# A change to a kernel

A Trainium2 kernel in raw Bass for eight cores. Each change is traced through the code before it is run; then its result is given, and at the end why.

## The inputs

From the reference program:

~~~python
D_MODEL = 1024
BATCH = 2
SEQ = 8192
DEPTH = 1
HEAD_DIM = 64
N_Q_HEADS = D_MODEL // HEAD_DIM
N_KV_HEADS = N_Q_HEADS // 8
GROUP = N_Q_HEADS // N_KV_HEADS
WINDOW = 128
BLOCK = 128
ATTN_WIDTH = N_Q_HEADS * HEAD_DIM
KV_WIDTH = N_KV_HEADS * HEAD_DIM
CONV_WIDTH = D_MODEL
CONV_K = 3
N_BRANCH = 2
D_FF = -(-8 * D_MODEL // (3 * 256)) * 256
IN_WIDTH = ATTN_WIDTH + 2 * KV_WIDTH + 3 * CONV_WIDTH + N_BRANCH * D_MODEL
N_MOD = 6
EPS = 1e-6
kernel_name = "hybrid_swa_sink_shortconv_gated_merge_adaln_block"
def setup_inputs(seed: int = 0) -> dict:
    key = jax.random.key(seed)
    ks = jax.random.split(key, 16)
    f32 = jnp.float32
    nrm = lambda k, shape, s: jax.random.normal(k, shape, f32) * s
    return {
        "x": nrm(ks[0], (BATCH, SEQ, D_MODEL), 1.0),
        "c": nrm(ks[1], (BATCH, D_MODEL), 1.0),
        "w_ada": nrm(ks[2], (DEPTH, D_MODEL, N_MOD * D_MODEL), D_MODEL ** -0.5),
        "b_ada": nrm(ks[3], (DEPTH, N_MOD * D_MODEL), 0.02),
        "g_mix": 1.0 + nrm(ks[4], (DEPTH, D_MODEL), 0.02),
        "w_in": nrm(ks[5], (DEPTH, D_MODEL, IN_WIDTH), D_MODEL ** -0.5),
        "b_in": nrm(ks[6], (DEPTH, IN_WIDTH), 0.02),
        "sinks": nrm(ks[7], (DEPTH, N_Q_HEADS), 0.5),
        "conv_w": nrm(ks[8], (DEPTH, CONV_K, CONV_WIDTH), CONV_K ** -0.5),
        "w_out": nrm(ks[9], (DEPTH, D_MODEL, D_MODEL), D_MODEL ** -0.5),
        "g_ffn": 1.0 + nrm(ks[10], (DEPTH, D_MODEL), 0.02),
        "w_ffn_in": nrm(ks[11], (DEPTH, D_MODEL, 2 * D_FF), D_MODEL ** -0.5),
        "w_ffn_out": nrm(ks[12], (DEPTH, D_FF, D_MODEL), D_FF ** -0.5),
        "g_final": 1.0 + nrm(ks[13], (D_MODEL,), 0.02),
    }
~~~

## The kernel

This version passes the check below. Parts that the changes do not touch are left out, as marked.

~~~python
import contextlib
import numpy as np
import concourse.bass as bass
import concourse.mybir as mybir
from concourse.bass_utils import run_bass_kernel_spmd
F32 = mybir.dt.float32
BF16 = mybir.dt.bfloat16
AF = mybir.ActivationFunctionType
ALU = mybir.AluOpType
AX = mybir.AxisListType
D = 1024
NT = 2048
NTH = NT + 128
DFF = 2816
NFC = 22
FGROUPS = [list(range(0, 8)), list(range(8, 15)), list(range(15, 22))]
NZ = 50
EPS = 1e-6
NCORES = 8
CW = 410
NCST = 163
class Op:
    __slots__ = ("eng", "fns", "deps", "cost", "prio", "dma", "nbytes", "idx", "sem", "value", "need",
                 "start", "end", "clock", "left", "users", "lat")
class Prog:
    ENGS = ("pe", "act", "dve", "pool", "sp")
    WINDOW = 0.25
    def __init__(self):
        self.ops = []
        self.segs = {}
        self.prio = 0.0
        self.sem_prev = {}
    def _touch(self, space, lo, hi):
        segs = self.segs.setdefault(space, [])
        out = []
        i = 0
        n = len(segs)
        a, b = 0, n
        while a < b:
            m = (a + b) // 2
            if segs[m][1] <= lo:
                a = m + 1
            else:
                b = m
        i = a
        pos = lo
        new = []
        j = i
        while j < n and segs[j][0] < hi:
            s = segs[j]
            if s[0] > pos:
                g = [pos, s[0], None, []]
                new.append(g)
                out.append(g)
                pos = s[0]
            if s[0] < pos:
                new.append([s[0], pos, s[2], list(s[3])])
                s = [pos, s[1], s[2], s[3]]
            if s[1] > hi:
                mid = [s[0], hi, s[2], list(s[3])]
                new.append(mid)
                out.append(mid)
                new.append([hi, s[1], s[2], s[3]])
                pos = hi
            else:
                new.append(s)
                out.append(s)
                pos = s[1]
            j += 1
        if pos < hi:
            g = [pos, hi, None, []]
            new.append(g)
            out.append(g)
        segs[i:j] = new
        return out
    def op(self, eng, fns, reads=(), writes=(), cost=0.3, dma=None, nbytes=0, prio=None, after=(), lat=0.0):
        o = Op()
        o.eng, o.cost, o.dma, o.nbytes, o.lat = eng, cost, dma, nbytes, lat
        o.fns = fns if isinstance(fns, list) else [fns]
        o.idx = len(self.ops)
        o.prio = self.prio if prio is None else prio
        o.deps = {}
        o.need = False
        for iv in reads:
            for s in self._touch(*iv):
                if s[2] is not None:
                    o.deps[s[2].idx] = "raw"
                s[3].append(o)
        for iv in writes:
            for s in self._touch(*iv):
                if s[2] is not None:
                    o.deps.setdefault(s[2].idx, "waw")
                for rd in s[3]:
                    if rd is not o:
                        o.deps.setdefault(rd.idx, "war")
                s[2] = o
                s[3] = []
        for p in after:
            o.deps.setdefault(p.idx, "raw")
        if dma is not None:
            if dma in self.sem_prev:
                o.deps[self.sem_prev[dma].idx] = "raw"
            self.sem_prev[dma] = o
        o.deps.pop(o.idx, None)
        self.ops.append(o)
        return o
    def schedule(self):
        ops = self.ops
        for o in ops:
            o.users = []
        for o in ops:
            o.left = len(o.deps)
            for d in o.deps:
                ops[d].users.append(o)
# ... lines 115 to 123 left out
        while done < len(ops):
# ... lines 125 to 151 left out
            else:
                o.end = free[e]
            done += 1
            for u in o.users:
                kind = u.deps[o.idx]
                if u.eng == e and o.dma is None:
                    r = o.end if (e == "pe" or kind == "war") else o.end + 0.06
                else:
                    r = o.end + (0.25 if e == "pe" else 0.12)
                u.value = None
                if u.left == len(u.deps):
                    u.start = 0.0
                u.start = max(u.start, r)
                u.left -= 1
                if u.left == 0:
                    ready[u.eng].append(u)
        self.order = order
        return order
    def link(self):
        ops = self.ops
        for o in ops:
            for d, kind in o.deps.items():
                p = ops[d]
                if p.dma is None and o.dma is None and p.eng == o.eng and (p.eng == "pe" or kind == "war"):
                    continue
                p.need = True
# ... lines 178 to 193 left out
        total = len(ops)
# ... lines 195 to 225 left out
        self.waits = waits
    def replay(self, eng, engine, sems):
        for o in self.order[eng]:
            for s, v in self.waits[o.idx].items():
                engine.wait_ge(sems[s], v)
            ins = None
            for fn in o.fns:
                ins = fn(engine)
            if o.dma is not None:
                ins.then_inc(sems[o.dma], 16)
            elif o.need:
                ins.then_inc(sems[eng], 1)
class Buf:
    def __init__(self, nc, name, offset, n, dt):
        self.t = nc.alloc_sbuf_tensor_at(name, [128, n], dt, offset=offset)
        self.at, self.n = offset, n
        self.es = 4 if dt == F32 else 2
    def __getitem__(self, ab):
        a, b = ab
        return self.t[:, a:b]
    def iv(self, a=0, b=None):
        b = self.n if b is None else b
        return ("s", self.at + a * self.es, self.at + b * self.es)
def act_us(n, ptr=1):
    return 0.17 + 0.09 * ptr + n * 0.000833
def dve_us(n, rate=1.0, psum=False):
    return (0.21 if psum else 0.17) + n * 0.00104 / rate
def pool_us(n):
    return 0.15 + n * 0.0023
MM = 0.2158
def build_program():
    nc = bass.Bass("TRN2", target_bir_lowering=False)
    P = Prog()
    def din(name, shape):
        return nc.dram_tensor(name, list(shape), F32, kind="ExternalInput").ap()
    xt_d = din("xt", [4, 128, 4096])
# ... lines 262 to 270 left out
    mscr_d = nc.dram_tensor("mscr", [4, 4, 1024], F32, kind="Internal").ap()
    out_d = nc.dram_tensor("out", [4, 128, 4096], F32, kind="ExternalOutput").ap()
    base = 16512
    A_X = base
    A_H = A_X + 65536
    A_MG = A_H + 34816
    A_K = A_MG + 32768
    A_V = A_K + 4352
    A_WS = A_V + 4352
    A_AT = A_WS + 16384
    A_C = A_AT + 48384
    def buf(name, at, n, dt):
        return Buf(nc, name, at, n, dt)
    X = buf("xres", A_X, 16384, F32)
    H = buf("h", A_H, 8 * NTH, BF16)
    MG = buf("mg", A_MG, 16384, BF16)
    KT = buf("kT", A_K, NTH, BF16)
    VS = buf("vS", A_V, NTH, BF16)
    WS = buf("ws", A_WS, 8192, BF16)
    QT = buf("qT", A_AT, 2048, BF16)
    U = buf("u", A_AT + 4096, 2052, F32)
    CV = buf("cv", A_AT + 12320, 2048, F32)
    TA = buf("ta", A_AT + 20512, 2048, F32)
    CX = buf("cx", A_AT + 28704, 820, F32)
    TG = buf("tg", A_AT + 32000, 1024, F32)
    RD = buf("rden", A_AT + 36096, 512, F32)
    NR = buf("nrm", A_AT + 38144, 768, F32)
    PT = buf("pT", A_AT + 41216, 3072, BF16)
    VT = buf("vT", A_AT + 47360, 512, BF16)
    XH = buf("xh", A_AT, 1024, F32)
    XN0 = buf("xn0", A_AT + 12320, 4096, BF16)
    XNH = buf("xnH", A_AT + 20512, 1024, BF16)
    XN = buf("xn", A_MG + 4096, 4096, BF16)
    WA = [buf("wadaA", A_MG, 8192, BF16), buf("wadaB", A_MG + 16384, 8192, BF16)]
    MROW = buf("mrow", A_MG + 12288, 1024, F32)
    FS = buf("fws", A_AT + 12320, 8192, BF16)
    SQ = buf("sq", A_AT + 28704, 1536, F32)
    ACC = buf("acc", A_AT, 1024, F32)
    RS = buf("rs", A_AT + 4096, 2048, F32)
    SG = buf("sg", A_AT + 41216, 1536, BF16)
    FO = buf("fwo", A_WS, 8192, BF16)
    F2 = buf("fws2", A_K, 4096, BF16)
    F3 = buf("fws3", A_AT + 34848, 2048, BF16)
    at = A_C
    places = {}
    for name, n, dt in (("cst", NCST, F32), ("mask", 896, BF16), ("onesf", 128, F32), ("onesb", 64, BF16),
                        ("scf", 8, F32), ("scb", 8, BF16), ("screp", 256, BF16), ("esink", 8, F32), ("hb", NZ, F32),
                        ("modc", 48, F32), ("a1", 8, F32), ("a2", 8, F32), ("ga1", 8, F32), ("eps", 1, F32),
# ... lines 319 to 322 left out
    CST, MASK, ONESF, ONESB = places["cst"], places["mask"], places["onesf"], places["onesb"]
    SCF, SCB, SCREP, ESINK, HB = places["scf"], places["scb"], places["screp"], places["esink"], places["hb"]
    MODC, A1, A2, GA1, EPSC, MC4 = places["modc"], places["a1"], places["a2"], places["ga1"], places["eps"], places["mc4"]
    SS, RSTD, IDENT = places["ss"], places["rstd"], places["ident"]
    O_C, O_BADA, O_GMIX, O_GFFN, O_GFIN, O_BIN, O_SINK, O_CONV, O_FLAG = 0, 8, 56, 64, 72, 80, 130, 138, 162
    def cst(o, n=1):
        return CST[o, o + n]
    cst_iv = CST.iv()
    es = contextlib.ExitStack()
    with es:
        psum = es.enter_context(nc.psum_tensor("psum", [128, 4096], F32))
        def bank(b, n=1):
            return psum[:, b * 512:(b + n) * 512]
        def pv_(b, n=1):
            return ("p", b, b + n)
        banks = [0, 1, 2, 3]
        rot = [0]
        def nb():
            rot[0] += 1
            return banks[rot[0] % len(banks)]
        def h_iv(col, n):
            return [H.iv(k * NTH + col, k * NTH + col + n) for k in range(8)]
        def hk(k, col, n):
            return H[k * NTH + col, k * NTH + col + n]
        h3 = H.t[:].rearrange("p (k t) -> p k t", k=8)
        P.prio = 0
        P.op("sp", lambda e: e.dma_start(out=CST.t[:], in_=cst_d), writes=[cst_iv], dma="d_cst", cost=0.1, nbytes=83000)
        P.op("pool", lambda e: e.dma_start(out=IDENT.t[:], in_=msk_d[:, 896:1024]), writes=[IDENT.iv()], dma="d_id", cost=0.6, nbytes=65536)
        def load_x(tt, src, after=()):
            last = None
            for q in range(2):
                a = tt * 4096 + q * 2048
                last = P.op("sp", lambda e, a=a, q=q: e.dma_start(out=X[a, a + 2048], in_=src[tt, :, q * 2048:(q + 1) * 2048]),
                     writes=[X.iv(a, a + 2048)], dma=f"d_x{tt}{q}", cost=0.1, nbytes=1048576, after=after)
            return last
        load_x(0, xtok_d)
        P.op("sp", lambda e: e.dma_start(out=XH.t[:], in_=xhalo_d), writes=[XH.iv()], dma="d_xh", cost=0.1, nbytes=524288)
        def load_wada(v, st, parts=4, after=()):
            w = 8192 // parts
            out = []
            for q in range(parts):
                out.append(P.op("pool", lambda e, q=q: e.dma_start(out=st[q * w, (q + 1) * w], in_=wada_d[v, :, q * w:(q + 1) * w]),
                                writes=[st.iv(q * w, (q + 1) * w)], dma=f"d_wa{st.at}_{q}", cost=0.7, nbytes=4194304 // parts, after=after))
            return out
        load_wada(1, WA[0])
        wa_parts = load_wada(0, WA[1])
        zsrc = {}
        for zi in range(NZ):
            zsrc[zi] = (win_d, zi)
        for co in range(8):
            zsrc[NZ + co] = (wout_d, co)
        zloaded = set()
        def load_z(zi, after=()):
            if zi in zloaded or zi not in zsrc:
                return
# ... lines 378 to 390 left out
        load_x(3, xtok_d, after=(x2,))
        P.op("dve", lambda e: e.memset(EPSC.t[:], EPS), writes=[EPSC.iv()], cost=0.1)
        P.op("dve", lambda e: e.memset(ONESF.t[:], 1.0), writes=[ONESF.iv()], cost=0.2)
        P.op("dve", lambda e: e.memset(ONESB.t[:], 1.0), writes=[ONESB.iv()], cost=0.2)
        P.op("act", lambda e: e.activation(out=SCF.t[:], in_=cst(O_C, 8), func=AF.Silu), reads=[cst_iv], writes=[SCF.iv()], cost=1.5)
        P.op("dve", lambda e: e.tensor_copy(out=SCB.t[:], in_=SCF.t[:]), reads=[SCF.iv()], writes=[SCB.iv()], cost=0.17)
        P.op("dve", lambda e: e.tensor_copy(out=SCREP.t[:].rearrange("p (k n) -> p k n", k=8),
                                            in_=SCF.t[:].rearrange("p (k o) -> p k o", o=1).to_broadcast([128, 8, 32])),
             reads=[SCF.iv()], writes=[SCREP.iv()], cost=0.5)
        P.op("dve", lambda e: e.tensor_scalar(out=HB.t[:], in0=cst(O_BIN, NZ), scalar1=0.5, scalar2=None, op0=ALU.mult),
             reads=[cst_iv], writes=[HB.iv()], cost=0.2)
        P.op("act", lambda e: e.activation(out=ESINK.t[:], in_=cst(O_SINK, 8), func=AF.Exp), reads=[cst_iv], writes=[ESINK.iv()], cost=1.5)
        def rstd_of(total, n, sd):
            b = nb()
            P.op("pe", [lambda e: e.matmul(bank(b)[:, 0:n], lhsT=ONESF.t[:], rhs=total[0][total[1], total[1] + n], start=True, stop=True)],
                 reads=[ONESF.iv(), total[0].iv(total[1], total[1] + n)], writes=[pv_(b)], cost=4 * n / 2400 + 0.2)
            d, o = sd
            P.op("act", lambda e: e.activation(out=d[o, o + n], in_=bank(b)[:, 0:n], func=AF.Sqrt, bias=EPSC.t[:], scale=1.0 / D),
                 reads=[pv_(b), EPSC.iv()], writes=[d.iv(o, o + n)], cost=act_us(n))
            P.op("dve", lambda e: e.reciprocal(out=d[o + n, o + 2 * n], in_=d[o, o + n]),
                 reads=[d.iv(o, o + n)], writes=[d.iv(o + n, o + 2 * n)], cost=0.1 + n * 0.0066)
        def scaled(src, a, n, rs, hcol, eng):
            d, o = rs
            P.op(eng, lambda e: e.tensor_tensor(out=h3[:, :, hcol:hcol + n], in0=src[a, a + 8 * n].rearrange("p (k t) -> p k t", k=8),
                                                in1=d[o, o + n].rearrange("p (o t) -> p o t", o=1).to_broadcast([128, 8, n]), op=ALU.mult),
                 reads=[src.iv(a, a + 8 * n), d.iv(o, o + n)], writes=h_iv(hcol, n),
                 cost=dve_us(8 * n) if eng == "dve" else pool_us(8 * n))
        def affine(hcol, n, acol, shcol, ivs):
            for k in range(8):
                P.op("dve", lambda e, k=k: e.tensor_scalar(out=hk(k, hcol, n), in0=hk(k, hcol, n), scalar1=acol[:, k:k + 1],
                                                           scalar2=shcol[:, k:k + 1], op0=ALU.mult, op1=ALU.add),
                     reads=ivs + [H.iv(k * NTH + hcol, k * NTH + hcol + n)], writes=[H.iv(k * NTH + hcol, k * NTH + hcol + n)],
                     cost=dve_us(n, 4))
        def stats(src, a, nblk, s0, out):
            for i in range(nblk):
                P.op("act", lambda e, i=i: e.activation(out=out[i * 1024, (i + 1) * 1024], in_=src[a + i * 1024, a + (i + 1) * 1024],
                                                        func=AF.Square, accum_out=SS[s0 + i, s0 + i + 1]),
                     reads=[src.iv(a + i * 1024, a + (i + 1) * 1024)], writes=[out.iv(i * 1024, (i + 1) * 1024), SS.iv(s0 + i, s0 + i + 1)],
                     cost=1.24)
        def roots(s0, n):
            P.op("act", lambda e: e.activation(out=RSTD[s0, s0 + n], in_=SS[s0, s0 + n], func=AF.Sqrt, bias=EPSC.t[:], scale=1.0 / D),
                 reads=[SS.iv(s0, s0 + n), EPSC.iv()], writes=[RSTD.iv(s0, s0 + n)], cost=1.6)
            P.op("dve", lambda e: e.reciprocal(out=RSTD[s0, s0 + n], in_=RSTD[s0, s0 + n]),
                 reads=[RSTD.iv(s0, s0 + n)], writes=[RSTD.iv(s0, s0 + n)], cost=0.16)
        def scale(src, a, nblk, s0, out, engs):
            for i in range(nblk):
                io = dict(reads=[src.iv(a + i * 1024, a + (i + 1) * 1024), RSTD.iv(s0 + i, s0 + i + 1)],
                          writes=[out.iv(i * 1024, (i + 1) * 1024)])
                if engs[i] == "act":
                    P.op("act", lambda e, i=i: e.activation(out=out[i * 1024, (i + 1) * 1024], in_=src[a + i * 1024, a + (i + 1) * 1024],
                                                            func=AF.Copy, scale=RSTD[s0 + i, s0 + i + 1]), cost=1.15, **io)
                else:
                    P.op("dve", lambda e, i=i: e.tensor_scalar(out=out[i * 1024, (i + 1) * 1024], in0=src[a + i * 1024, a + (i + 1) * 1024],
                                                               scalar1=RSTD[s0 + i, s0 + i + 1], scalar2=None, op0=ALU.mult), cost=0.75, **io)
        def turn(xn, nblk, hcol, bks, engs):
            n = nblk * 128
            per = 1024 // n
            for g in range(8 // per):
                b = bks[g] if bks else nb()
                tp = bank(b).bitcast(BF16)
                P.op("pe", [lambda e, j=j, i=i, g=g, tp=tp: e.transpose(tp[:, j * n + i * 128:j * n + (i + 1) * 128],
                                                                 xn[i * 1024 + (g * per + j) * 128, i * 1024 + (g * per + j + 1) * 128],
                                                                 IDENT.t[:]) for j in range(per) for i in range(nblk)],
                     reads=[xn.iv(), IDENT.iv()], writes=[pv_(b)], cost=0.105 * per * nblk)
                for j in range(per):
                    k = g * per + j
                    io = dict(reads=[pv_(b), A1.iv(), MODC.iv(0, 8)], writes=[H.iv(k * NTH + hcol, k * NTH + hcol + n)])
                    src = tp[:, j * n:(j + 1) * n]
                    if engs[g % len(engs)] == "act":
                        P.op("act", lambda e, k=k, src=src: e.activation(out=hk(k, hcol, n), in_=src, func=AF.Identity,
                                                                         bias=MODC[k, k + 1], scale=A1[k, k + 1]), cost=act_us(n), **io)
                    else:
                        P.op("dve", lambda e, k=k, src=src: e.tensor_scalar(out=hk(k, hcol, n), in0=src, scalar1=A1[k, k + 1],
                                                                            scalar2=MODC[k, k + 1], op0=ALU.mult, op1=ALU.add),
                             cost=dve_us(n, 1, True), **io)
        def prep(tt):
            stats(X, tt * 4096, 4, 1 + 4 * tt, XN)
            roots(1 + 4 * tt, 4)
            scale(X, tt * 4096, 4, 1 + 4 * tt, XN, ("act", "dve", "act", "dve"))
        def turned(tt):
            turn(XN, 4, 128 + 512 * tt, None, ("dve",))
        stats(X, 0, 4, 1, XN0)
        stats(XH, 0, 1, 0, XNH)
        roots(0, 5)
        scale(X, 0, 4, 1, XN0, ("dve", "act", "dve", "dve"))
        scale(XH, 0, 1, 0, XNH, ("act",))
        def mods_cols(v, st, half):
            b = nb()
            for k in range(8):
                P.op("pe", [lambda e, k=k, j=j: e.matmul(bank(b)[:, j:j + 1], lhsT=st[k * 1024 + j * 128, k * 1024 + (j + 1) * 128],
                                                         rhs=SCB[k, k + 1], start=(k == 0 and j == 0), stop=(k == 7 and j == 7),
                                                         skip_group_check=True) for j in range(8)],
                     reads=[st.iv(k * 1024, (k + 1) * 1024), SCB.iv()], writes=[pv_(b)], cost=0.8)
            P.op("dve", lambda e: e.tensor_tensor(out=MODC[v * 8, v * 8 + 8], in0=bank(b)[:, 0:8], in1=cst(O_BADA + 8 * v, 8), op=ALU.add),
                 reads=[pv_(b), cst_iv], writes=[MODC.iv(v * 8, v * 8 + 8)], cost=0.2)
        mods_cols(1, WA[0], 0)
        P.op("dve", lambda e: e.scalar_tensor_tensor(out=A1.t[:], in0=MODC[8, 16], scalar=1.0, in1=cst(O_GMIX, 8), op0=ALU.add, op1=ALU.mult),
             reads=[MODC.iv(8, 16), cst_iv], writes=[A1.iv()], cost=0.2)
        mods_cols(0, WA[1], 0)
        turn(XN0, 4, 128, (4, 5, 6, 7), ("dve", "act"))
        turn(XNH, 1, 0, None, ("act", "dve"))
        uses = {zi: 4 for zi in range(NZ + 8)}
        for zi in [0, 1] + [2 + 6 * c + which for c in range(8) for which in (2, 3)]:
            uses[zi] = 5
        def used(zi):
            uses[zi] -= 1
            if uses[zi] == 0:
                load_z(zi + 8)
        def group(zi, col, n):
# ... lines 500 to 505 left out
            return b
        def bias(zi):
            return cst(O_BIN + zi)
        def k_tile(col, n):
# ... lines 510 to 524 left out
        def k_v(tt):
            k_tile(128 + 512 * tt, 512)
            v_tile(128 + 512 * tt, 512)
        def ZB(c, which):
            return 2 + 6 * c + which
        Q_, GA_, CX_, CC_, CB_, GC_ = range(6)
        marks = []
# ... lines 532 to 592 left out
        def kbs(s):
            return [kb for kb in (2 * s - 1, 2 * s) if kb <= 15]
# ... lines 595 to 620 left out
        def pv(c, s, o):
            def part(kb, bk, c0, w, p0, start):
                out = []
                for den in (0, 256):
# ... lines 625 to 631 left out
            def ivs(kb):
                return [VS.iv((kb + 1) * 128, (kb + 2) * 128), ONESB.iv(), PT.iv(o, o + 1024)]
# ... lines 634 to 658 left out
        def merge(c, i):
            a = 256 * i
            no = (i % 3) * 256
            m0 = c * 2048 + a
            P.op("pool", lambda e: e.tensor_tensor(out=MG[m0, m0 + 256], in0=NR[no, no + 256], in1=CV[a, a + 256], op=ALU.add),
                 reads=[NR.iv(no, no + 256), CV.iv(a, a + 256)], writes=[MG.iv(m0, m0 + 256)], cost=pool_us(256))
        def mods_rows(slot, v):
            load_wada(v, WA[1], 2, after=(marks[-1],))
            for hf in range(2):
                b = nb()
                P.op("pe", [lambda e, i=i, q=q, b=b, hf=hf: e.matmul(bank(b)[32 * q:32 * q + 32, :], lhsT=SCREP[(4 * i + q) * 32, (4 * i + q + 1) * 32],
                                                         rhs=WA[1][(4 * i + q) * 1024 + hf * 512, (4 * i + q) * 1024 + hf * 512 + 512],
                                                         start=(i == 0), stop=(i == 1), skip_group_check=True, tile_position=(0, 32 * q))
                            for i in range(2) for q in range(4)],
                     reads=[WA[1].iv(), SCREP.iv()], writes=[pv_(b)], cost=0.8)
                P.op("act", lambda e, hf=hf, b=b: e.activation(out=MROW[hf * 512, hf * 512 + 512], in_=bank(b), func=AF.Copy),
                     reads=[pv_(b)], writes=[MROW.iv(hf * 512, hf * 512 + 512)], cost=act_us(512, 0))
            dv = ("d", slot, slot + 1)
            P.op("sp", lambda e: e.dma_start(out=mscr_d[slot], in_=MROW.t[0:128:32, :]), reads=[MROW.iv()], writes=[dv],
                 dma="d_mr", cost=0.1, nbytes=16384)
            mo = slot * 32
            P.op("sp", lambda e: e.dma_start(out=MC4[mo, mo + 32].rearrange("p (q j) -> p q j", q=4),
                                             in_=mscr_d[slot].rearrange("q (j p) -> p q j", p=128),
                                             allow_slow_non_contiguous=True),
                 reads=[dv], writes=[MC4.iv(mo, mo + 32)], dma="d_mc", cost=0.1, nbytes=600000)
            P.op("dve", lambda e: e.tensor_reduce(out=MODC[v * 8, v * 8 + 8], in_=MC4[mo, mo + 32].rearrange("p (q j) -> p j q", q=4),
                                                  axis=AX.X, op=ALU.add),
                 reads=[MC4.iv(mo, mo + 32)], writes=[MODC.iv(v * 8, v * 8 + 8)], cost=0.2)
            P.op("dve", lambda e: e.tensor_tensor(out=MODC[v * 8, v * 8 + 8], in0=MODC[v * 8, v * 8 + 8], in1=cst(O_BADA + 8 * v, 8), op=ALU.add),
                 reads=[MODC.iv(v * 8, v * 8 + 8), cst_iv], writes=[MODC.iv(v * 8, v * 8 + 8)], cost=0.2)
            if v == 4:
                P.op("dve", lambda e: e.scalar_tensor_tensor(out=A2.t[:], in0=MODC[32, 40], scalar=1.0, in1=cst(O_GFFN, 8),
                                                             op0=ALU.add, op1=ALU.mult),
                     reads=[MODC.iv(32, 40), cst_iv], writes=[A2.iv()], cost=0.2)
            if v == 2:
                P.op("dve", lambda e: e.tensor_scalar(out=GA1.t[:], in0=MODC[16, 24], scalar1=0.5, scalar2=None, op0=ALU.mult),
                     reads=[MODC.iv(16, 24)], writes=[GA1.iv()], cost=0.2)
        pos = [100.0]
        def step_pos(n=1):
            pos[0] += n
            P.prio = pos[0]
# ... lines 700 to 708 left out
        def attn(c, s):
            o = scores(c, s)
            pv(c, s, o)
        for c in range(8):
            conv_done.clear()
            if c == 0:
# ... lines 715 to 718 left out
                for t in range(4):
# ... lines 720 to 727 left out
                    if t > 0:
                        seq += conv[max(2, cut[t - 1]):cut[t]]
                seq += conv[cut[3]:cut[4]]
            else:
                seq = [lambda t=t: q_tile(c, t) for t in range(4)] + [lambda t=t: ga_tile(c, t) for t in range(4)] + conv_seq(c, False)
            n = len(seq)
            first = n - 18
            steps = 0
            for i, f in enumerate(seq):
                step_pos()
                f()
                if c == 3 and i < 4:
                    load_x(i, xt_d, after=(marks[-1],))
                if c in (1, 2) and i == 2:
                    mods_rows(2 * (c - 1), (3, 4, 2, 5)[2 * (c - 1)])
                if c in (1, 2) and i == 14:
                    mods_rows(2 * (c - 1) + 1, (3, 4, 2, 5)[2 * (c - 1) + 1])
                if i >= first and steps < 9 and (i - first) % 2 == 1:
                    attn(c, steps)
                    steps += 1
            while steps < 9:
                attn(c, steps)
                steps += 1
            assert not pending
        def xi(tt, co, lo=0, n=512):
            a = (tt * 8 + co) * 512 + lo
            return a, a + n
        sqn = [0]
        def square_add(tt, co, lo, n, acc, addeng):
            a0, a1 = xi(tt, co, lo, n)
            if co == 0:
                P.op("act", lambda e: e.activation(out=ACC[acc, acc + n], in_=X[a0, a1], func=AF.Square),
                     reads=[X.iv(a0, a1)], writes=[ACC.iv(acc, acc + n)], cost=act_us(n, 0))
                return
            o = (sqn[0] % 3) * 512
            sqn[0] += 1
            P.op("act", lambda e: e.activation(out=SQ[o, o + n], in_=X[a0, a1], func=AF.Square),
                 reads=[X.iv(a0, a1)], writes=[SQ.iv(o, o + n)], cost=act_us(n, 0))
            P.op(addeng, lambda e: e.tensor_tensor(out=ACC[acc, acc + n], in0=ACC[acc, acc + n], in1=SQ[o, o + n], op=ALU.add),
                 reads=[ACC.iv(acc, acc + n), SQ.iv(o, o + n)], writes=[ACC.iv(acc, acc + n)],
                 cost=pool_us(n) if addeng == "pool" else dve_us(n))
        def w_out(tt, co):
            zi = NZ + co
            s = zi % 8
            b = nb()
            P.op("pe", [lambda e, c=c: e.matmul(bank(b), lhsT=WS[s * 1024 + c * 128, s * 1024 + (c + 1) * 128],
                                                rhs=MG[c * 2048 + tt * 512, c * 2048 + (tt + 1) * 512], start=(c == 0), stop=(c == 7))
                        for c in range(8)],
                 reads=[WS.iv(s * 1024, (s + 1) * 1024)] + [MG.iv(c * 2048 + tt * 512, c * 2048 + (tt + 1) * 512) for c in range(8)],
                 writes=[pv_(b)], cost=8 * MM)
            a0, a1 = xi(tt, co)
            P.op("dve", lambda e: e.scalar_tensor_tensor(out=X[a0, a1], in0=bank(b), scalar=GA1[co, co + 1], in1=X[a0, a1],
                                                         op0=ALU.mult, op1=ALU.add),
                 reads=[pv_(b), GA1.iv(), X.iv(a0, a1)], writes=[X.iv(a0, a1)], cost=dve_us(512, 1, True))
            square_add(tt, co, 0, 512, (tt % 2) * 512, "pool")
        def second_norm(tt):
            ro = (tt % 2) * 1024
            rstd_of((ACC, (tt % 2) * 512), 512, (RS, ro))
            P.prio = pos[0] + 9
            for k in range(8):
                a = tt * 4096 + k * 512
                P.op("dve", lambda e, a=a, k=k: e.tensor_tensor(out=hk(k, 128 + 512 * tt, 512), in0=X[a, a + 512], in1=RS[ro + 512, ro + 1024], op=ALU.mult),
                     reads=[X.iv(a, a + 512), RS.iv(ro + 512, ro + 1024)], writes=[H.iv(k * NTH + 128 + 512 * tt, k * NTH + 640 + 512 * tt)],
                     cost=dve_us(512))
            affine(128 + 512 * tt, 512, A2.t, MODC[24, 32], [A2.iv(), MODC.iv(24, 32)])
        floaded = set()
        sgn = [0]
        def fslot(zi):
            if zi < LASTZ + 8:
                return FS, zi % 8 * 1024
            i = zi - LASTZ - 8
            return (F2, i * 1024) if i < 4 else (F3, (i - 4) * 1024)
        LASTZ = 2 * FGROUPS[2][0]
        def load_f(zi):
            if zi in floaded or zi >= 2 * NFC:
                return
            floaded.add(zi)
            w, o = fslot(zi)
            P.op("pool", lambda e: e.dma_start(out=w[o, o + 1024], in_=wfi_d[zi]),
                 writes=[w.iv(o, o + 1024)], dma=f"d_f{w.at}_{o}", cost=0.6, nbytes=524288)
        def load_fo(jl, j):
            P.op("pool", lambda e: e.dma_start(out=FO[jl * 1024, (jl + 1) * 1024], in_=wfo_d[j]),
                 writes=[FO.iv(jl * 1024, (jl + 1) * 1024)], dma=f"d_fo{jl}", cost=0.6, nbytes=524288)
        def ff_in(j, jl, tt):
            bs = []
            for z in (2 * j, 2 * j + 1):
                w, wo = fslot(z)
                b = nb()
                bs.append(b)
                P.op("pe", [lambda e, k=k, w=w, wo=wo, b=b: e.matmul(bank(b), lhsT=w[wo + k * 128, wo + (k + 1) * 128],
                                                                     rhs=hk(k, 128 + tt * 512, 512), start=(k == 0), stop=(k == 7)) for k in range(8)],
                     reads=[w.iv(wo, wo + 1024)] + h_iv(128 + tt * 512, 512), writes=[pv_(b)], cost=8 * MM)
            o = (sgn[0] % 3) * 512
            sgn[0] += 1
            P.op("act", lambda e: e.activation(out=SG[o, o + 512], in_=bank(bs[0]), func=AF.Silu),
                 reads=[pv_(bs[0])], writes=[SG.iv(o, o + 512)], cost=act_us(512, 0))
            m0 = jl * 2048 + tt * 512
            P.op("dve", lambda e: e.tensor_tensor(out=MG[m0, m0 + 512], in0=bank(bs[1]), in1=SG[o, o + 512], op=ALU.mult),
                 reads=[pv_(bs[1]), SG.iv(o, o + 512)], writes=[MG.iv(m0, m0 + 512)], cost=dve_us(512, 1, True))
        def ff_out(nj, tt, co, lo, n):
            b = nb()
            P.op("pe", [lambda e, jl=jl: e.matmul(bank(b)[:, 0:n], lhsT=FO[jl * 1024 + co * 128, jl * 1024 + (co + 1) * 128],
                                                  rhs=MG[jl * 2048 + tt * 512 + lo, jl * 2048 + tt * 512 + lo + n],
                                                  start=(jl == 0), stop=(jl == nj - 1)) for jl in range(nj)],
                 reads=[FO.iv(jl * 1024 + co * 128, jl * 1024 + (co + 1) * 128) for jl in range(nj)]
                 + [MG.iv(jl * 2048 + tt * 512 + lo, jl * 2048 + tt * 512 + lo + n) for jl in range(nj)],
                 writes=[pv_(b)], cost=nj * max(n / 2400 + 0.0025, 0.1))
            a0, a1 = xi(tt, co, lo, n)
            P.op("dve", lambda e: e.scalar_tensor_tensor(out=X[a0, a1], in0=bank(b)[:, 0:n], scalar=MODC[40 + co, 41 + co], in1=X[a0, a1],
                                                         op0=ALU.mult, op1=ALU.add),
                 reads=[pv_(b), MODC.iv(40, 48), X.iv(a0, a1)], writes=[X.iv(a0, a1)], cost=dve_us(n, 1, True))
        outs = []
        def finish_tile(tt, lo, n, i):
            ro = (i % 2) * 1024
            rstd_of((ACC, (i % 2) * 512), n, (RS, ro))
            for co in range(8):
                a0, a1 = xi(tt, co, lo, n)
                P.op("dve", lambda e, co=co, a0=a0, a1=a1: e.scalar_tensor_tensor(
                        out=X[a0, a1], in0=X[a0, a1], scalar=cst(O_GFIN + co), in1=RS[ro + n, ro + 2 * n], op0=ALU.mult, op1=ALU.mult),
                     reads=[X.iv(a0, a1), RS.iv(ro + n, ro + 2 * n), cst_iv], writes=[X.iv(a0, a1)], cost=dve_us(n))
                if co % 2 == 1:
                    s = f"d_o{co // 2}"
                    src = X[tt * 4096 + (co - 1) * 512, tt * 4096 + (co + 1) * 512].rearrange("p (k t) -> p k t", k=2)[:, :, lo:lo + n]
                    dst = out_d[tt, :, (co - 1) * 512:(co + 1) * 512].rearrange("p (k t) -> p k t", k=2)[:, :, lo:lo + n]
                    P.op("sp", lambda e, src=src, dst=dst: e.dma_start(out=dst, in_=src),
                         reads=[X.iv(*xi(tt, co - 1, lo, n)), X.iv(*xi(tt, co, lo, n))], writes=[("o", tt * 100 + co * 10 + lo // 256, tt * 100 + co * 10 + lo // 256 + 1)],
                         dma=s, cost=0.1, nbytes=n * 1024)
        banks[:] = [4, 5, 6, 7, 0, 1, 2, 3]
        rot[0] = -1
        for z in range(6):
            load_f(z)
        for what, tt in (("w", 0), ("w", 1), ("w", 2), ("f", 0), ("w", 3), ("f", 1), ("f", 2), ("f", 3)):
            if what == "w":
                for co in range(8):
                    step_pos()
                    w_out(tt, co)
                second_norm(tt)
            else:
                for j in range(3):
                    step_pos(2)
                    ff_in(j, j, tt)
        for G, js in enumerate(FGROUPS):
            last = G == len(FGROUPS) - 1
            nj = len(js)
            if last:
                for j in js:
                    load_f(2 * j)
                    load_f(2 * j + 1)
            else:
                for j in js[3 if G == 0 else 0:]:
                    load_f(2 * j)
                    load_f(2 * j + 1)
                    for tt in range(4):
                        step_pos(2)
                        ff_in(j, js.index(j), tt)
            for jl, j in enumerate(js):
                load_fo(jl, j)
            tiles = [(tt, 0, 512) for tt in range(4)] if not last else [(0, 0, 512), (1, 0, 512), (2, 0, 512), (3, 0, 256), (3, 256, 256)]
            for i, (tt, lo, n) in enumerate(tiles):
                if last and lo == 0:
                    for jl, j in enumerate(js):
                        step_pos(2)
                        ff_in(j, jl, tt)
                for co in range(8):
                    step_pos()
                    ff_out(nj, tt, co, lo, n)
                    if last:
                        square_add(tt, co, lo, n, (i % 2) * 512, "pool" if i < len(tiles) - 1 else "dve")
                if last:
                    P.prio = pos[0] + (6 if i < len(tiles) - 2 else 3)
                    finish_tile(tt, lo, n, i)
        P.schedule()
        P.link()
        sems = {}
        for s in list(Prog.ENGS) + sorted(P.dma_cnt):
            sems[s] = es.enter_context(nc.semaphore("s_" + s))
        block = es.enter_context(nc.Block())
        @block.tensor
        def _(eng):
            P.replay("pe", eng, sems)
        @block.scalar
        def _(eng):
            P.replay("act", eng, sems)
        @block.vector
        def _(eng):
            P.replay("dve", eng, sems)
        @block.gpsimd
        def _(eng):
            P.replay("pool", eng, sems)
        @block.sync
        def _(eng):
            P.replay("sp", eng, sems)
            for i in range(4):
                eng.wait_ge(sems[f"d_o{i}"], P.dma_cnt[f"d_o{i}"])
    return nc, P
def _col(vec, nchunks):
    return np.asarray(vec, np.float32).reshape(nchunks, 128).T
def prepare_inputs(x, c, w_ada, b_ada, g_mix, w_in, b_in, sinks, conv_w, w_out, g_ffn, w_ffn_in, w_ffn_out, g_final):
    f32 = np.float32
# ... lines 927 to 976 left out
        cst = np.concatenate([_col(c[b], 8), _col(b_ada, 48), _col(g_mix, 8), _col(g_ffn, 8), _col(g_final, 8), b_in[cols].T,
                              sink_col, convw_col, flag], axis=1)
        msk = np.concatenate([cur, prev, cur, prev, zero if first else prev, cur, prev, eye], axis=1)
        in_maps.append(dict(xt=xt, xtok=xtok, xhalo=xhalo, cst=np.ascontiguousarray(cst.astype(f32)), msk=np.ascontiguousarray(msk),
                            w_ada_l=w_ada_l, w_in_l=w_in_l, w_out_l=w_out_l, w_fi_l=w_fi_l, w_fo_l=w_fo_l))
    return in_maps
_CACHE = {}
# ... lines 984 to 995 left out
~~~

## The check

Each version is built for the chip and then run in the instruction-level simulator with its race detector on. The run must end, and the outputs must be finite and agree with the reference within bounds. A version can fail by a data race, a semaphore race, a deadlock, NaN or inf, wrong values, a read of memory that it has not written, or a refusal by the build. The simulator fills memory that was never written with NaN and refuses most reads of bytes that still belong to an earlier tile.

## Change 1, to the kernel above

~~~diff
--- before.py
+++ after.py
@@ -30,6 +30,7 @@
         self.segs = {}
         self.prio = 0.0
         self.sem_prev = {}
+        self.last = {}
     def _touch(self, space, lo, hi):
         segs = self.segs.setdefault(space, [])
         out = []
@@ -102,6 +103,7 @@
                 o.deps[self.sem_prev[dma].idx] = "raw"
             self.sem_prev[dma] = o
         o.deps.pop(o.idx, None)
+        self.last[eng] = o
         self.ops.append(o)
         return o
     def schedule(self):
@@ -161,7 +163,7 @@
                 u.value = None
                 if u.left == len(u.deps):
                     u.start = 0.0
-                u.start = max(u.start, r)
+                u.start = max(u.start, r + u.lat)
                 u.left -= 1
                 if u.left == 0:
                     ready[u.eng].append(u)
@@ -348,19 +350,19 @@
         P.prio = 0
         P.op("sp", lambda e: e.dma_start(out=CST.t[:], in_=cst_d), writes=[cst_iv], dma="d_cst", cost=0.1, nbytes=83000)
         P.op("pool", lambda e: e.dma_start(out=IDENT.t[:], in_=msk_d[:, 896:1024]), writes=[IDENT.iv()], dma="d_id", cost=0.6, nbytes=65536)
-        def load_x(tt, src, after=()):
+        def load_x(tt, src, after=(), only=None):
             last = None
-            for q in range(2):
+            for q in range(2) if only is None else (only,):
                 a = tt * 4096 + q * 2048
                 last = P.op("sp", lambda e, a=a, q=q: e.dma_start(out=X[a, a + 2048], in_=src[tt, :, q * 2048:(q + 1) * 2048]),
                      writes=[X.iv(a, a + 2048)], dma=f"d_x{tt}{q}", cost=0.1, nbytes=1048576, after=after)
             return last
         load_x(0, xtok_d)
         P.op("sp", lambda e: e.dma_start(out=XH.t[:], in_=xhalo_d), writes=[XH.iv()], dma="d_xh", cost=0.1, nbytes=524288)
-        def load_wada(v, st, parts=4, after=()):
+        def load_wada(v, st, parts=4, after=(), only=None):
             w = 8192 // parts
             out = []
-            for q in range(parts):
+            for q in range(parts) if only is None else (only,):
                 out.append(P.op("pool", lambda e, q=q: e.dma_start(out=st[q * w, (q + 1) * w], in_=wada_d[v, :, q * w:(q + 1) * w]),
                                 writes=[st.iv(q * w, (q + 1) * w)], dma=f"d_wa{st.at}_{q}", cost=0.7, nbytes=4194304 // parts, after=after))
             return out
@@ -400,10 +402,10 @@
         P.op("dve", lambda e: e.tensor_scalar(out=HB.t[:], in0=cst(O_BIN, NZ), scalar1=0.5, scalar2=None, op0=ALU.mult),
              reads=[cst_iv], writes=[HB.iv()], cost=0.2)
         P.op("act", lambda e: e.activation(out=ESINK.t[:], in_=cst(O_SINK, 8), func=AF.Exp), reads=[cst_iv], writes=[ESINK.iv()], cost=1.5)
-        def rstd_of(total, n, sd):
+        def rstd_of(total, n, sd, slack=1.5):
             b = nb()
             P.op("pe", [lambda e: e.matmul(bank(b)[:, 0:n], lhsT=ONESF.t[:], rhs=total[0][total[1], total[1] + n], start=True, stop=True)],
-                 reads=[ONESF.iv(), total[0].iv(total[1], total[1] + n)], writes=[pv_(b)], cost=4 * n / 2400 + 0.2)
+                 reads=[ONESF.iv(), total[0].iv(total[1], total[1] + n)], writes=[pv_(b)], cost=4 * n / 2400 + 0.2, lat=slack)
             d, o = sd
             P.op("act", lambda e: e.activation(out=d[o, o + n], in_=bank(b)[:, 0:n], func=AF.Sqrt, bias=EPSC.t[:], scale=1.0 / D),
                  reads=[pv_(b), EPSC.iv()], writes=[d.iv(o, o + n)], cost=act_us(n))
@@ -421,8 +423,15 @@
                                                            scalar2=shcol[:, k:k + 1], op0=ALU.mult, op1=ALU.add),
                      reads=ivs + [H.iv(k * NTH + hcol, k * NTH + hcol + n)], writes=[H.iv(k * NTH + hcol, k * NTH + hcol + n)],
                      cost=dve_us(n, 4))
-        def stats(src, a, nblk, s0, out):
+        def stats(src, a, nblk, s0, out, engs=("act",)):
             for i in range(nblk):
+                if engs[i % len(engs)] == "dve":
+                    P.op("dve", lambda e, i=i: e.scalar_tensor_tensor(out=out[i * 1024, (i + 1) * 1024], in0=src[a + i * 1024, a + (i + 1) * 1024],
+                                                                      scalar=1.0, in1=src[a + i * 1024, a + (i + 1) * 1024], op0=ALU.mult,
+                                                                      op1=ALU.mult, accum_out=SS[s0 + i, s0 + i + 1]),
+                         reads=[src.iv(a + i * 1024, a + (i + 1) * 1024)],
+                         writes=[out.iv(i * 1024, (i + 1) * 1024), SS.iv(s0 + i, s0 + i + 1)], cost=1.3)
+                    continue
                 P.op("act", lambda e, i=i: e.activation(out=out[i * 1024, (i + 1) * 1024], in_=src[a + i * 1024, a + (i + 1) * 1024],
                                                         func=AF.Square, accum_out=SS[s0 + i, s0 + i + 1]),
                      reads=[src.iv(a + i * 1024, a + (i + 1) * 1024)], writes=[out.iv(i * 1024, (i + 1) * 1024), SS.iv(s0 + i, s0 + i + 1)],
@@ -462,11 +471,11 @@
                     else:
                         P.op("dve", lambda e, k=k, src=src: e.tensor_scalar(out=hk(k, hcol, n), in0=src, scalar1=A1[k, k + 1],
                                                                             scalar2=MODC[k, k + 1], op0=ALU.mult, op1=ALU.add),
-                             cost=dve_us(n, 1, True), **io)
+                             cost=0.1 + n * 0.00073, **io)
         def prep(tt):
-            stats(X, tt * 4096, 4, 1 + 4 * tt, XN)
+            stats(X, tt * 4096, 4, 1 + 4 * tt, XN, ("act", "dve") if tt == 1 else ("act", "act", "act", "dve"))
             roots(1 + 4 * tt, 4)
-            scale(X, tt * 4096, 4, 1 + 4 * tt, XN, ("act", "dve", "act", "dve"))
+            scale(X, tt * 4096, 4, 1 + 4 * tt, XN, ("dve",) * 4 if tt == 1 else ("dve", "act", "dve", "dve"))
         def turned(tt):
             turn(XN, 4, 128 + 512 * tt, None, ("dve",))
         stats(X, 0, 4, 1, XN0)
@@ -488,7 +497,7 @@
              reads=[MODC.iv(8, 16), cst_iv], writes=[A1.iv()], cost=0.2)
         mods_cols(0, WA[1], 0)
         turn(XN0, 4, 128, (4, 5, 6, 7), ("dve", "act"))
-        turn(XNH, 1, 0, None, ("act", "dve"))
+        turn(XNH, 1, 0, None, ("dve",))
         uses = {zi: 4 for zi in range(NZ + 8)}
         for zi in [0, 1] + [2 + 6 * c + which for c in range(8) for which in (2, 3)]:
             uses[zi] = 5
@@ -663,7 +672,6 @@
             P.op("pool", lambda e: e.tensor_tensor(out=MG[m0, m0 + 256], in0=NR[no, no + 256], in1=CV[a, a + 256], op=ALU.add),
                  reads=[NR.iv(no, no + 256), CV.iv(a, a + 256)], writes=[MG.iv(m0, m0 + 256)], cost=pool_us(256))
         def mods_rows(slot, v):
-            load_wada(v, WA[1], 2, after=(marks[-1],))
             for hf in range(2):
                 b = nb()
                 P.op("pe", [lambda e, i=i, q=q, b=b, hf=hf: e.matmul(bank(b)[32 * q:32 * q + 32, :], lhsT=SCREP[(4 * i + q) * 32, (4 * i + q + 1) * 32],
@@ -736,12 +744,15 @@
             for i, f in enumerate(seq):
                 step_pos()
                 f()
-                if c == 3 and i < 4:
-                    load_x(i, xt_d, after=(marks[-1],))
-                if c in (1, 2) and i == 2:
-                    mods_rows(2 * (c - 1), (3, 4, 2, 5)[2 * (c - 1)])
-                if c in (1, 2) and i == 14:
-                    mods_rows(2 * (c - 1) + 1, (3, 4, 2, 5)[2 * (c - 1) + 1])
+                at = (c - 1) * n + i
+                if c in (1, 2, 3):
+                    m, r = divmod(at - 1, 19)
+                    if 0 <= m < 4 and r % 3 == 0 and r < 12:
+                        load_wada((3, 4, 2, 5)[m], WA[1], 4, after=(P.last["act"],), only=r // 3)
+                    if 0 <= m < 4 and r == 15:
+                        mods_rows(m, (3, 4, 2, 5)[m])
+                if c in (4, 5) and i % 6 == 2 and i < 24:
+                    load_x((c - 4) * 2 + i // 12, xt_d, after=(P.last["act"],), only=i // 6 % 2)
                 if i >= first and steps < 9 and (i - first) % 2 == 1:
                     attn(c, steps)
                     steps += 1
@@ -789,7 +800,11 @@
                 P.op("dve", lambda e, a=a, k=k: e.tensor_tensor(out=hk(k, 128 + 512 * tt, 512), in0=X[a, a + 512], in1=RS[ro + 512, ro + 1024], op=ALU.mult),
                      reads=[X.iv(a, a + 512), RS.iv(ro + 512, ro + 1024)], writes=[H.iv(k * NTH + 128 + 512 * tt, k * NTH + 640 + 512 * tt)],
                      cost=dve_us(512))
-            affine(128 + 512 * tt, 512, A2.t, MODC[24, 32], [A2.iv(), MODC.iv(24, 32)])
+            for k in range(8):
+                iv = H.iv(k * NTH + 128 + 512 * tt, k * NTH + 640 + 512 * tt)
+                P.op("act", lambda e, k=k: e.activation(out=hk(k, 128 + 512 * tt, 512), in_=hk(k, 128 + 512 * tt, 512), func=AF.Identity,
+                                                        bias=MODC[24 + k, 25 + k], scale=A2[k, k + 1]),
+                     reads=[iv, A2.iv(), MODC.iv(24, 32)], writes=[iv], cost=act_us(512))
         floaded = set()
         sgn = [0]
         def fslot(zi):
@@ -837,16 +852,25 @@
                                                          op0=ALU.mult, op1=ALU.add),
                  reads=[pv_(b), MODC.iv(40, 48), X.iv(a0, a1)], writes=[X.iv(a0, a1)], cost=dve_us(n, 1, True))
         outs = []
-        def finish_tile(tt, lo, n, i):
+        def finish_tile(tt, lo, n, i, on_dve=()):
             ro = (i % 2) * 1024
-            rstd_of((ACC, (i % 2) * 512), n, (RS, ro))
+            P.prio = pos[0] + (5 if n == 512 else 0)
+            rstd_of((ACC, (i % 2) * 512), n, (RS, ro), 1.5 if n == 512 else 0.0)
+            P.prio = pos[0] + (14 if n == 512 else 1)
             for co in range(8):
                 a0, a1 = xi(tt, co, lo, n)
-                P.op("dve", lambda e, co=co, a0=a0, a1=a1: e.scalar_tensor_tensor(
-                        out=X[a0, a1], in0=X[a0, a1], scalar=cst(O_GFIN + co), in1=RS[ro + n, ro + 2 * n], op0=ALU.mult, op1=ALU.mult),
-                     reads=[X.iv(a0, a1), RS.iv(ro + n, ro + 2 * n), cst_iv], writes=[X.iv(a0, a1)], cost=dve_us(n))
+                rs = RS[ro + n, ro + 2 * n]
+                io = dict(reads=[X.iv(a0, a1), RS.iv(ro + n, ro + 2 * n), cst_iv], writes=[X.iv(a0, a1)])
+                if n == 512 or co in on_dve:
+                    P.op("dve", lambda e, co=co, a0=a0, a1=a1: e.scalar_tensor_tensor(
+                            out=X[a0, a1], in0=X[a0, a1], scalar=cst(O_GFIN + co), in1=rs, op0=ALU.mult, op1=ALU.mult), cost=dve_us(n), **io)
+                else:
+                    P.op("act", lambda e, co=co, a0=a0, a1=a1: e.activation(out=X[a0, a1], in_=X[a0, a1], func=AF.Copy, scale=cst(O_GFIN + co)),
+                         reads=[X.iv(a0, a1), cst_iv], writes=[X.iv(a0, a1)], cost=act_us(n), prio=P.prio - 8)
+                    P.op("pool", lambda e, a0=a0, a1=a1: e.tensor_tensor(out=X[a0, a1], in0=X[a0, a1], in1=rs, op=ALU.mult),
+                         cost=pool_us(n), **io)
                 if co % 2 == 1:
-                    s = f"d_o{co // 2}"
+                    s = f"d_o{co // 2 + (4 if lo else 0)}"
                     src = X[tt * 4096 + (co - 1) * 512, tt * 4096 + (co + 1) * 512].rearrange("p (k t) -> p k t", k=2)[:, :, lo:lo + n]
                     dst = out_d[tt, :, (co - 1) * 512:(co + 1) * 512].rearrange("p (k t) -> p k t", k=2)[:, :, lo:lo + n]
                     P.op("sp", lambda e, src=src, dst=dst: e.dma_start(out=dst, in_=src),
@@ -854,7 +878,7 @@
                          dma=s, cost=0.1, nbytes=n * 1024)
         banks[:] = [4, 5, 6, 7, 0, 1, 2, 3]
         rot[0] = -1
-        for z in range(6):
+        for z in range(8):
             load_f(z)
         for what, tt in (("w", 0), ("w", 1), ("w", 2), ("f", 0), ("w", 3), ("f", 1), ("f", 2), ("f", 3)):
             if what == "w":
@@ -863,7 +887,7 @@
                     w_out(tt, co)
                 second_norm(tt)
             else:
-                for j in range(3):
+                for j in range(4):
                     step_pos(2)
                     ff_in(j, j, tt)
         for G, js in enumerate(FGROUPS):
@@ -874,7 +898,7 @@
                     load_f(2 * j)
                     load_f(2 * j + 1)
             else:
-                for j in js[3 if G == 0 else 0:]:
+                for j in js[4 if G == 0 else 0:]:
                     load_f(2 * j)
                     load_f(2 * j + 1)
                     for tt in range(4):
@@ -882,20 +906,32 @@
                         ff_in(j, js.index(j), tt)
             for jl, j in enumerate(js):
                 load_fo(jl, j)
-            tiles = [(tt, 0, 512) for tt in range(4)] if not last else [(0, 0, 512), (1, 0, 512), (2, 0, 512), (3, 0, 256), (3, 256, 256)]
-            for i, (tt, lo, n) in enumerate(tiles):
-                if last and lo == 0:
-                    for jl, j in enumerate(js):
-                        step_pos(2)
-                        ff_in(j, jl, tt)
-                for co in range(8):
+            def out_of(i, tt, lo, n, cos, end):
+                for co in cos:
                     step_pos()
                     ff_out(nj, tt, co, lo, n)
                     if last:
-                        square_add(tt, co, lo, n, (i % 2) * 512, "pool" if i < len(tiles) - 1 else "dve")
-                if last:
-                    P.prio = pos[0] + (6 if i < len(tiles) - 2 else 3)
+                        square_add(tt, co, lo, n, (i % 2) * 512, "pool" if not end or co in (1, 2) else "dve")
+                if last and n == 512:
                     finish_tile(tt, lo, n, i)
+            def in_of(tt, part):
+                for j in part:
+                    step_pos(2)
+                    ff_in(j, js.index(j), tt)
+            every = list(range(8))
+            if not last:
+                for tt in range(4):
+                    out_of(tt, tt, 0, 512, every, False)
+                continue
+            in_of(0, js)
+            for tt in range(1, 4):
+                in_of(tt, js[:1])
+                out_of(tt - 1, tt - 1, 0, 512, every, False)
+                in_of(tt, js[1:])
+            out_of(3, 3, 0, 256, every, False)
+            out_of(4, 3, 256, 256, every, True)
+            finish_tile(3, 0, 256, 3, (6, 7))
+            finish_tile(3, 256, 256, 4, every)
         P.schedule()
         P.link()
         sems = {}
@@ -917,7 +953,7 @@
         @block.sync
         def _(eng):
             P.replay("sp", eng, sems)
-            for i in range(4):
+            for i in range(8):
                 eng.wait_ge(sems[f"d_o{i}"], P.dma_cnt[f"d_o{i}"])
     return nc, P
 def _col(vec, nchunks):
~~~

### Trace

1. The hunks, in order.
 - `Prog.last`, set in `op`: the latest op recorded per engine.
 - `schedule`: the start estimate gains `u.lat`; ordering only.
 - `load_x`, `load_wada`: new `only`, one part per call; buffers X and WA, semaphores `d_x..` and `d_wa.._q`.
 - `rstd_of`: `slack` becomes `lat`.
 - `stats`: a DVE branch writing XN and SS; `prep`, `turned`, `turn(XNH)`: engine choices and a cost.
 - `mods_rows`: loses its load; the c loop now calls loads and rows by `at`, over c = 1, 2, 3. WA[1], MROW, MC4 and MODC are touched.
 - X reload moves from c = 3 to c = 4, 5.
 - `second_norm`: affine moves to ACT, on H.
 - `finish_tile`: ACT and Pool variants, semaphores `d_o4`..`d_o7`.
 - FFN: 8 preloaded slots, four j in the first pass; the last group is reordered through `out_of` and `in_of`.
 - `sync`: final wait over 8 semaphores.

2. Scheduling edits. Does `lat` affect correctness? It only raises `u.start`; `left` still gates readiness, so the order stays topological. `P.last["act"]` passes into `after`, which gives `o.deps.setdefault(p.idx, "raw")`, an earlier op. No cycle can form.

3. `load_wada(..., 4, only=q)`. Width is 8192/4 = 2048 and the calls at r = 0, 3, 6, 9 give q = 0, 1, 2, 3: all of WA[1]. Each part has its own semaphore, chained by `sem_prev`. `mods_rows` at r = 15 reads `WA[1].iv()`, so RAW edges from all four parts exist. The next load of WA[1] gets WAR edges from those matmuls.

4. `stats` on DVE. `out` is bf16 XN, in0 and in1 are the same fp32 X block, so both SBUF inputs start in one quadrant. SS and XN are declared as writes. The Trainium skill says an accumulator output is a second instruction of the op; its semaphore rides on the builder's instruction. The exact accumulation rule of this form is not stated there; the sum of x·x is the plain reading.

5. Placement of `mods_rows`: `at = (c - 1) * n + i`, `m, r = divmod(at - 1, 19)`. Rows run at r = 15, so at = 16, 35, 54, 73. What is n? For c ≥ 1 it is 4 + 4 + len(conv_seq), and conv_seq is left out. The printed lines bound it: `first = n - 18`, and `uses` gives CX and CC five uses per c and the other z four, so the conv part plausibly holds 5 + 5 + 4 + 4 = 18 tiles, n = 26. The constants agree: 3·26 = 78 against 1 + 4·19 = 77. If n were 24 or less, at = 73 would never be reached inside c = 3 and slot 3 would be missing; if 37 or more, c = 3 would have no rows call.

6. With n = 26: at = 16 is c = 1, i = 16; at = 35 is c = 2, i = 9; at = 54 is c = 3, i = 2; at = 73 is c = 3, i = 21. Before the change the last call was c = 2, i = 14. So two calls moved into c = 3.

7. Which bytes do they touch? `MROW = buf("mrow", A_MG + 12288, 1024, F32)` covers A_MG + 12288 to A_MG + 16384. `merge(c, i)` writes `MG[m0, m0 + 256]` with m0 = c·2048 + 256·i, bf16. For c = 3, m0 starts at 6144, byte 12288. MROW is exactly MG chunk 3. WA[1] begins at byte 16384, chunks 4 to 7, which are untouched until c = 4, so WA[1] is fine.

8. Are any merges of c = 3 recorded before i = 21? attn runs at odd `i - first` with first = 8: i = 9, 11, 13, 15, 17, 19 precede it (the rows call stands before attn at i = 21 also). That is s = 0 to 5, key blocks up to 10, so several 256-token query blocks are finished. The post and pending lines are left out, and merges might be held back. The limit is printed: `no = (i % 3) * 256`, so NR has three slots for eight merges, RD has 512 columns, and PSUM has eight banks of which `banks` rotates four. Results of five query blocks cannot all wait without being overwritten. At least merge(3, 0) and merge(3, 1) are therefore recorded earlier. For at = 54, i = 2, no attention of c = 3 has begun, so that call is harmless.

9. Does dependency tracking save the data? `_touch` gives the MROW activation a WAW edge on those merges and a WAR edge on nothing that would rescue them. So the ACT write is correctly ordered after the merge, and overwrites it. No race is raised. Later merges of c = 3 wait for the `mscr_d` DMA by WAR and rewrite their own columns only; the early columns keep MROW contents.

10. What does `w_out` then read? Its rhs is `MG[c * 2048 + tt * 512, ...]` for c = 0..7, with c = 3 for tt = 0. Those bytes are fp32 modulation partial sums read as bf16 pairs. The low half of an fp32 sum has nearly random exponent bits, so about one in 256 such elements has exponent 255, Inf or NaN, and many others are of order 1e30. The activation writes both halves in full over 128 partitions (each of the four 32-row groups is one replicated row, still 1024 distinct values per group). Even the first 256 bf16 columns hold 128 low halves in each of four distinct rows, about 512 random patterns, so roughly two non-finite ones per merge, and five merges make this nearly certain. Magnitudes alone also overflow when squared in `square_add`.

11. Remaining places. X reload in c = 4, 5: i = 2, 8, 14, 20 give (tile, half) pairs (0,0), (0,1), (1,0), (1,1), then tiles 2 and 3; all eight parts are loaded before `w_out`. FS has eight slots, z = 0..7 fills them once, and `js[4 if G == 0 else 0:]` continues at j = 4 with load_f(8) into slot 0, ordered by WAR.

12. `second_norm` on ACT writes H in place with declared intervals; bias and scale are [128,1] columns, legal for ACTIVATE.

13. `finish_tile` for i = 3 and 4: ACC at 512 and 0, RS at 1024 and 0, so the two halves do not share slots. The ACT pre-scale writes X after `square_add` read it (WAR edge), and the Pool multiply follows by RAW. Pool touches SBUF only. `d_o4`..`d_o7` arise from lo = 256, co odd, so the eight final waits exist.

14. Weighing. Semaphores, orderings and operands close. The fault is the fourth `mods_rows`, moved into c = 3 while MROW shares bytes with MG chunk 3. It holds on every schedule because the recorded order fixes it, given n near 26. Non-finite values are the forecast first symptom, with finite wrong values the second possibility should no such bit pattern arise.

Verdict before the run: it produces NaN or inf (chance of passing: 12 in 100).

### Result

The version read memory that it had not written, or went out of bounds.

~~~text
RuntimeError: Attempt to read data for sbuf tensor mg_45 (id: 8) accessed memory that's potentially conflicting with
  - mrow_65 (line 242, 
~~~

## Trying a fix

Steps 7 to 9 found it: `mg_45` is MG, `mrow_65` is MROW on chunk 3, and the harmful rows call of c = 3 is slot m = 3. The message is cut inside MROW's entry. All four calls must precede c = 3's merges; SBUF likely lacks 4096 spare bytes, so the period shrinks.

~~~diff
--- before.py
+++ after.py
@@ -747,8 +747,8 @@
                 at = (c - 1) * n + i
                 if c in (1, 2, 3):
-                    m, r = divmod(at - 1, 19)
+                    m, r = divmod(at - 1, 14)
                     if 0 <= m < 4 and r % 3 == 0 and r < 12:
                         load_wada((3, 4, 2, 5)[m], WA[1], 4, after=(P.last["act"],), only=r // 3)
-                    if 0 <= m < 4 and r == 15:
+                    if 0 <= m < 4 and r == 13:
                         mods_rows(m, (3, 4, 2, 5)[m])
                 if c in (4, 5) and i % 6 == 2 and i < 24:
~~~

Rows calls now fall at 14, 28, 42 and 56. With the likely n = 26 the last is c = 3, i = 4, before attention starts at i = 9, so all eight merges of chunk 3 follow MROW and overwrite it. Loads at r = 0, 3, 6, 9 still precede r = 13. The risks are the inferred n, rotated PSUM banks held across calls in left-out code, and a hidden second fault such as the DVE accumulation in `stats`. Chance of passing: 84 in 100.

The patched version passed the check.

The run confirms that moving the calls to 14, 28, 42 and 56 cures the fault; the patched version was not run on a chip. It gives up the wider spacing: loads and rows calls are now packed into 14 positions. "All four calls must precede" holds only while MROW stays on chunk 3; bytes at `A_X`, reloaded from c = 4, may be another place, which rests on the left-out c = 0 lines having finished with X. n = 26 and the lack of 4096 spare bytes were guesses, which the pass does not prove.

## Why change 1 failed

The deciding rule comes from the check: the simulator refuses most reads, through another tensor, of bytes that still belong to one tensor's last write, even when the writes are ordered. The reader is likely the `w_out` matmul; the message names tensors, not the instruction.

Before the change all four rows calls ran in c = 1 and 2, ahead of every merge of c = 3, and those merges then rewrote the whole chunk. By the code a chip would be harmed: `w_out` would consume modulation sums in place of merged activations. Not run.

The trace in hindsight. The cause was right but the predicted first symptom was not. Steps 7 to 9 decided it.

Step 14 is false in "Non-finite values are the forecast first symptom": the simulator refuses the read of `mg` before any wrong value is reported. Step 10's estimate of non-finite patterns was therefore never tested.

Steps 5, 6 and 8 rest in part on left-out lines, `conv_seq` among them; the first result bears out that a write through MROW followed a merge of c = 3, and the pass agrees, but neither fixes n. Step 4's accumulation form stays open on a chip. Step 1 is false in listing `turned` among the changed parts: the diff prints it only as context, and what changes there is the DVE cost in `turn`, with `prep` and the `turn(XNH, ...)` call. That slip does not bear on the verdict. The patched version's pass showed no second fault.

To carry over. When calls that write a scratch buffer are moved later in a loop, compare the scratch bytes with the chunk that each later trip stores there. A dependency tracker orders the overwrite but does not prevent it, and where the overwrite went through another tensor this simulator refuses most reads of those bytes before any wrong value appears.
